# A change to a kernel

A Trainium2 kernel in Tile. Each change is traced through the code before it is run; then its result is given, and at the end why.

## The inputs

From the reference program:

~~~python
D_MODEL = 1024
BATCH = 1
SEQ = 512
DEPTH = 1
CHUNK = 64
Q_BLOCK = 128
MEM_LEN = 256
HEAD_DIM = 64
BR_W = 512
N_BRANCH = 4
A_HEADS = BR_W // (2 * HEAD_DIM)
F_HEADS = BR_W // HEAD_DIM
CONV_W = BR_W
CONV_K = 31
SC_W = BR_W
SC_K = 3
IN_COLS = 3 * BR_W + (3 * BR_W + F_HEADS) + 2 * CONV_W + 3 * SC_W
X_HEADS = 4
X_HEAD_DIM = 128
X_W = X_HEADS * X_HEAD_DIM
D_FF = 2816
FFN_K = 3
EPS = 1e-6
kernel_name = "hybrid_parallel_gated_streaming_encoder"
_drawn_inputs = setup_inputs
def setup_inputs(seed: int = 0) -> dict:
    key = jax.random.key(seed)
    ks = iter(jax.random.split(key, 48))
    L, D = DEPTH, D_MODEL
    def nrm(shape, scale):
        return jax.random.normal(next(ks), shape, jnp.float32) * scale
    def gain(shape):
        return 1.0 + nrm(shape, 0.05)
    return {
        "x": nrm((BATCH, SEQ, D), 1.0),
        "mem": nrm((BATCH, MEM_LEN, D), 1.0),
        "norm_mix_pre": gain((L, D)),
        "norm_mix_post": gain((L, D)),
        "w_in": nrm((L, D, IN_COLS), D ** -0.5),
        "b_fgt": 2.0 + nrm((L, F_HEADS), 0.1),
        "lam_q1": nrm((L, HEAD_DIM), 0.1),
        "lam_k1": nrm((L, HEAD_DIM), 0.1),
        "lam_q2": nrm((L, HEAD_DIM), 0.1),
        "lam_k2": nrm((L, HEAD_DIM), 0.1),
        "diff_norm": gain((L, 2 * HEAD_DIM)),
        "b_glu": nrm((L, 2 * CONV_W), 0.02),
        "conv_dw": nrm((L, CONV_K, CONV_W), CONV_K ** -0.5),
        "conv_dw_b": nrm((L, CONV_W), 0.02),
        "conv_ln_g": gain((L, CONV_W)),
        "conv_ln_b": nrm((L, CONV_W), 0.02),
        "sc_w": nrm((L, SC_K, SC_W), SC_K ** -0.5),
        "w_branch": nrm((L, N_BRANCH, BR_W, D), BR_W ** -0.5),
        "w_gate": nrm((L, D, N_BRANCH * D), D ** -0.5),
        "b_gate": nrm((L, N_BRANCH * D), 0.02),
        "w_out": nrm((L, D, D), D ** -0.5),
        "norm_x_pre": gain((L, D)),
        "norm_x_post": gain((L, D)),
        "norm_mem": gain((L, D)),
        "w_xq": nrm((L, D, X_W), D ** -0.5),
        "w_xkv": nrm((L, D, 2 * X_W), D ** -0.5),
        "w_xo": nrm((L, X_W, D), X_W ** -0.5),
        "norm_ffn_pre": gain((L, D)),
        "norm_ffn_post": gain((L, D)),
        "w_up": nrm((L, D, 2 * D_FF), D ** -0.5),
        "ffn_dw": nrm((L, FFN_K, 2 * D_FF), FFN_K ** -0.5),
        "ffn_dw_b": nrm((L, 2 * D_FF), 0.02),
        "w_down": nrm((L, D_FF, D), D_FF ** -0.5),
    }
def setup_inputs(seed=0):
    import zlib
    import numpy as np
    out = dict(_drawn_inputs(seed))
    spreads = {}
    factors = {'b_fgt': 40.664,
     'lam_q1': 200.0,
     'lam_k2': 200.0,
     'b_glu': 7.569,
     'conv_dw_b': 4.499,
     'conv_ln_g': 2.99,
     'conv_ln_b': 8.0,
     'b_gate': 8.0,
     'ffn_dw_b': 4.171,
     'diff_norm': 3.879,
     'lam_k1': 8.0}
    for name, (base, spread) in spreads.items():
        noise = np.random.default_rng([zlib.crc32(name.encode()), seed]).standard_normal(out[name].shape)
        drawn = base * np.exp(spread * noise) if base else spread * noise
        out[name] = __import__('jax').numpy.asarray(drawn.astype(out[name].dtype))
    for name, factor in factors.items():
        out[name] = (out[name] * factor).astype(out[name].dtype)
    return out
~~~

## The kernel

This version passes the check below. Parts that the changes do not touch are left out, as marked.

~~~python
import math
from collections import deque
from contextlib import ExitStack
from types import SimpleNamespace
import concourse.bass as bass
import concourse.tile as tile
from concourse import mybir
from concourse._compat import with_exitstack
F32 = mybir.dt.float32
F32R = mybir.dt.float32r
AF = mybir.ActivationFunctionType
ALU = mybir.AluOpType
AX = mybir.AxisListType
PSUM = bass.MemoryType.PSUM
DRAM = bass.MemoryType.DRAM
P = 128
S = 512
D = 1024
NT = S // P
NK = D // P
BR = 512
HD = 64
MEM = 256
DFF = 2816
NF = DFF // P
EPS = 1e-6
# ... lines 27 to 32 stand in the diff
O_AQ, O_AK, O_AV, O_FQ, O_FK, O_FV, O_FG = 0, 512, 1024, 1536, 2048, 2560, 3072
O_CA, O_CG, O_SX, O_SB, O_SC = 3080, 3592, 4104, 4616, 5128
class Background:
    def __init__(self, rate, width):
        self.queue, self.rate, self.width = [], rate, width
        self.clock = self.last = self.credit = 0.0
    def add(self, gen, name):
        self.queue.append([name, gen, 0.0])
    def step(self, task):
        try:
            cost, wait = next(task[1])
        except StopIteration:
            self.queue.remove(task)
            return 0.0
        task[2] = self.clock + wait
        return cost
    def tick(self):
        self.credit = min(self.credit + (self.clock - self.last) * self.rate, 4.0)
        self.last = self.clock
        for task in list(self.queue[:self.width]):
            while self.credit > 0 and task in self.queue and task[2] <= self.clock:
                self.credit -= self.step(task)
    def drain(self, name, done=lambda: False):
        while not done() and any(t[0] == name for t in self.queue):
            for task in [t for t in self.queue if t[0] == name][:self.width]:
                self.step(task)
@with_exitstack
def hybrid_layer(ctx: ExitStack, tc: tile.TileContext, a: dict, out: bass.AP):
    nc = tc.nc
    V, A, G, PE, SP = nc.vector, nc.scalar, nc.gpsimd, nc.tensor, nc.sync
    gp = ctx.enter_context(tc.tile_pool(name="g", bufs=1))
    psum = ctx.enter_context(tc.tile_pool(name="ps", bufs=4, space=PSUM))
    dram = ctx.enter_context(tc.tile_pool(name="dr", bufs=1, space=DRAM))
    turn_of = SimpleNamespace(n=0, shared=True)
# ... lines 67 to 76 left out
    w_up, w_down = a["w_up"][0], a["w_down"][0]
    ident = gp.tile([P, P], F32, name="ident")
    G.memset(ident, 0.0)
    G.affine_select(out=ident, in_=ident, pattern=[[-1, P]], compare_op=ALU.not_equal, fill=1.0,
                    base=0, channel_multiplier=1)
    nhalf = gp.tile([P, 8], F32, name="nhalf")
    G.memset(nhalf[:, :4], -0.5)
    G.memset(nhalf[:, 4:], EPS)
# ... lines 85 to 104 left out
    def weights_tile(kind):
        i = w_used[kind]
        w_used[kind] += 1
        return w_tiles.pop((kind, i), None) or gp.tile([P, WB], F32R, tag=f"{kind}{i % 4}", name=kind)
    def split(ps, hi, lo, scale=None):
        if scale is None:
            A.copy(hi, ps)
            V.tensor_tensor(lo, ps, hi.bitcast(F32), ALU.subtract)
        else:
            A.activation(hi, ps, AF.Copy if isinstance(scale, float) else AF.Identity, scale=scale)
            V.scalar_tensor_tensor(lo, ps, scale, hi.bitcast(F32), ALU.mult, ALU.subtract)
    def same(ins):
        return ins
    def load_raw(src, shape, order=same, more=False):
        n = int(math.prod(shape[1:]))
        if more:
# ... lines 121 to 123 left out
            raw = ns.xr.pop(0)
            ns.xr.append(raw)
# ... lines 126 to 128 left out
        order(SP.dma_start(t.rearrange("p (k c) -> p k c", k=shape[1]) if len(shape) == 3 else t, src))
        return raw, shape
    def split_weights(raw, shape, low=V, order=same, shift=0):
# ... lines 132 to 139 left out
        low.tensor_tensor(lo, raw[:, :n], hi.bitcast(F32), ALU.subtract)
# ... lines 141 to 146 left out
    def run_blocks(jobs, ahead=3):
        jobs = iter(jobs)
        pending = []
        def fetch():
            while True:
                job = next(jobs, None)
                if job is None:
                    return
                if job[1] is None:
                    pending.append((job[0]() if callable(job[0]) else job[0] or (), job[2]))
                else:
                    pending.append((load_weights(*job[:2], *job[3:]), job[2]))
                if job[0] is not None:
                    return
        for _ in range(ahead):
            fetch()
        while pending:
            if pending[0][0]:
                fetch()
            w, body = pending.pop(0)
# ... lines 167 to 185 left out
    def by_pass(ps, w, act, sl):
        hi, lo = w
        nk = hi.shape[1]
        for h in range(2):
            ks = range(h * nk // 2, (h + 1) * nk // 2)
            for i, (w_p, x_p) in enumerate(((hi, act[0]), (lo, act[0]), (hi, act[1]))):
                for k in ks:
                    matmul(ps[:, sl], w_p[:, k, :], x_p[:, k, sl], i == k == 0, i == 2 and k == nk - 1)
    def rstd_of(pool, parts, n=1, late=False):
        m = pool.tile([P, n], F32, tag="st_m", name="st_m", bufs=4)
        r = pool.tile([P, n], F32, tag="st_r", name="st_r", bufs=4)
        G.tensor_tensor(m, parts[0], eps[:, :n], ALU.add)
        for i, part in enumerate(parts[1:], 2):
            (V if late and i == len(parts) else G).tensor_tensor(m, m, part, ALU.add)
        G.tensor_tensor(r, m, nhalf[:, :n], ALU.pow)
        return r
    def normed(pool, x_t, gain, y_t, ends=None):
        ms = pool.tile([P, 1], F32, tag="st_s", name="st_s", bufs=4)
        A.activation(y_t, x_t, AF.Square, scale=1.0 / math.sqrt(D), accum_out=ms)
        r = rstd_of(pool, [ms])
        n = D // len(gain)
        for i, g in enumerate(gain):
            end = V.scalar_tensor_tensor(y_t[:, i * n:(i + 1) * n], x_t[:, i * n:(i + 1) * n], r, g, ALU.mult, ALU.mult)
        if ends is not None:
            ends.append(end.ins)
# ... lines 211 to 221 left out
    def new_ht():
        if ht_tiles:
            return ht_tiles.pop(0), ht_tiles.pop(0)
# ... lines 225 to 242 left out
    gain_src = m2bp.tile([1, D], F32, tag="y8b", name="gain_src", bufs=2)
    keep(A.dma_start(gain_src, a["norm_mix_pre"]))
    gain_row = m1p.tile([P, D], F32, tag="pth", name="gain_row", bufs=2)
    keep(G.memset(gain_row[:, 512:], 0.0))
# ... lines 247 to 253 left out
    xs = m1p.tile([P, NT, D], F32, tag="v", name="xs")
    space(m1p, "gap11", LINE - 64)
    for t in range(2):
        keep(SP.dma_start(xs[:, t], x_d[t * P:(t + 1) * P, :]))
    raw_a = [e4() for _ in range(2)]
    mask_a = gp.tile([P, S], F32, name="mask_a")
    G.memset(mask_a, 0.0)
    G.memset(mask_a[0:HD, S - HD:S], BIG)
    for i in range(2):
        keep(SP.dma_start(blocks4(raw_a[i]), first_cols(O_CA, 4 * i)[0]))
    raw_g = [load_raw(*first_cols(O_CG, 4 * i), keep) for i in range(2)]
    for t in range(2, NT):
        keep(SP.dma_start(xs[:, t], x_d[t * P:(t + 1) * P, :]))
# ... lines 267 to 280 left out
    for i, plan in enumerate(plans):
        r_t = m1p.tile([P, P], F32, tag="fbias" if i == 2 else "ck", name=f"rows{i}", bufs=2)
        n = 0
        for name, src, cnt in plan:
            tc.keep_in_program_order(SP.dma_start(r_t[n:n + cnt, :], src))
            where[name] = (i, n)
            n += cnt
        rows.append((r_t, n))
    gain = [bank("sc"), bank("sc")]
    glu = [bank("mm") for _ in range(2)]
    def busy(n):
        keep(PE.matmul(glu[0][:, :n], ones, rest[:, 0, :n], start=True, stop=True))
    for _ in range(3):
# ... lines 294 to 297 left out
    for t in range(2):
        y_t = m1p.tile([P, D], F32, tag="ptl", name="nt", bufs=2)
        parts = [m1p.tile([P, 1], F32, tag=f"st_s{i}", name=f"st_s{i}", bufs=2) for i in range(2)]
        keep(A.activation(y_t[:, :512], xs[:, t, :512], AF.Square, scale=1.0 / math.sqrt(D), accum_out=parts[0]))
        keep(V.tensor_tensor_reduce(y_t[:, 512:], xs[:, t, 512:], xs[:, t, 512:], scale=1.0 / D, scalar=0.0,
                                    op0=ALU.mult, op1=ALU.add, accum_out=parts[1]))
        y01.append(y_t)
        m = m1p.tile([P, 1], F32, tag="st_m", name="st_m", bufs=4)
        r01.append(m1p.tile([P, 1], F32, tag="st_r", name="st_r", bufs=4))
        keep(V.scalar_tensor_tensor(m, parts[1], EPS, parts[0], ALU.add, ALU.add))
        keep(G.tensor_tensor(r01[t], m, nhalf[:, :1], ALU.pow))
    for _ in range(3):
        busy(256)
    wa = [m1p.tile([P, 6 * S], F32R, tag="qk", name="wa", bufs=2)[:, HALF_SHIFT:HALF_SHIFT + 4 * S].rearrange(
        "p (a b) -> p a b", a=4) for _ in range(2)]
# ... lines 313 to 316 left out
    def low_a(i, h):
        keep(G.tensor_tensor(wa[i][:, 2 + h], raw_a[i][:, h], wa[i][:, h].bitcast(F32), ALU.subtract))
# ... lines 319 to 330 left out
    def low(t, half):
        keep(V.tensor_tensor(place(t, half, 1), turned[t, half].rearrange("p (k c) -> p k c", k=4),
                             place(t, half, 0).bitcast(F32), ALU.subtract))
# ... lines 334 to 369 left out
    casts = []
    w_g = [split_weights(*raw, V, lambda ins: casts.append(keep(ins)), HALF_SHIFT) for raw in raw_g]
    glu.extend(bank("av") for _ in range(2))
    for i in range(2):
        for p in range(3):
            first_half(i, p, w_g[i], glu[2:])
            if p == 2 - 2 * i:
                with tc.issue_after(casts[-1].ins):
                    y_t = normed(m1p, xs[:, 2 + i], gain, m1p.tile([P, D], F32, tag="ptl", name="nt", bufs=2))
                to_channels(y_t, ht, 2 + i)
    def pc(name, j=0, n=1):
        i, base = where[name]
        return par[i][:, base + j:base + j + n]
    def to_columns():
        for i, (r_t, n) in enumerate(rows):
            ps = bank("tr")
            transpose(ps[:, :n], r_t[:n, :], n)
            t = gp.tile([P, P], F32, name=f"par{i}")
            V.tensor_copy(t[:, :n], ps[:, :n])
            par.append(t)
    def scaled(name, n, factor):
        t = small[f"s_{name}"]
        V.tensor_scalar(t, pc(name, 0, n), factor, None, ALU.mult)
        return t
    half = {}
    def finish_init():
        to_columns()
        half["glu"] = scaled("b_glu", 8, 0.5)
        half["gate"] = scaled("b_gate", 32, 0.5)
        half["ln_g"] = scaled("ln_g", 4, 0.5)
        half["ln_b"] = scaled("ln_b", 4, 0.5)
        half["dn"] = scaled("dn", 1, 1.0 - LAMBDA_INIT)
    lam, bfg = small["lam"], small["bfg"]
    class Sums:
# ... lines 404 to 423 stand in the diff
            return {(0, 0): (self.w[rows[0], :S], t2), (0, 1): (t1, t3), (1, 0): (self.w[rows[1], :],),
                    (1, 1): (n4,)}[phase, job]
    def load_parts(raw, parts):
        c = 0
        for x in parts:
            SP.dma_start(raw[:, c:c + x.shape[1]], x)
            c += x.shape[1]
    def activation_sums(x, z, eng):
        eng.tensor_tensor(x[:, 2], x[:, 1], z[:, 1], ALU.add)
        eng.tensor_tensor(x[:, 3], x[:, 0], x[:, 1], ALU.subtract)
        eng.tensor_tensor(x[:, 1], x[:, 2], x[:, 0], ALU.subtract)
        eng.tensor_tensor(z[:, 2], z[:, 0], x[:, 1], ALU.subtract)
    SEVEN = {(0, 0): (("M1", 0), ("M6", 1)), (0, 1): (("M5", 2), ("M7", 3)),
             (1, 0): (("M2", 0), ("M3", 2)), (1, 1): (("M4", 1),)}
    def seven_banks(phase):
        names = (("M2", "sc"), ("M3", "tr"), ("M4", "mm")) if phase else (("M1", "sc"), ("M6", "tr"), ("M5", "mm"),
                                                                         ("M7", "av"))
        return {name: [bank(tag) for _ in range(2)] for name, tag in names}
    def y8(dtype=F32R):
        return m2p.tile([P, 4, S], dtype, tag="y8", name="y8", bufs=2)
    def y8b(dtype=F32R):
        return m2bp.tile([P, 4, S], dtype, tag="y8b", name="y8b", bufs=2)
    acc = [m2p.tile([P, S], F32, tag=f"acc{m}", name=f"acc{m}") for m in range(NK)]
    y = {}
    def taps(dst, src, w, n):
        for k in range(n - 1):
            s = n - 1 - k
            ins = V.scalar_tensor_tensor(dst[:, s:], src[:, :S - s], w(k), dst[:, s:], ALU.mult, ALU.add)
        return ins
    conv_u, conv_y = y8(F32), y8(F32)
    def c_jobs():
        st = {}
        def done(j, part, ps):
            if part == 0:
# ... lines 458 to 460 left out
            e = st.pop(j)
# ... lines 462 to 485 left out
    def lam_task():
        keep(G.dma_start(bfg, a["b_fgt"][0].partition_broadcast(P)))
        e = e4()
        vec = e[:, 0, :6 * HD].rearrange("p (i c) -> p i c", i=6)
        for i in range(2):
            G.dma_start(vec[:, i, :], a[f"lam_q{i + 1}"][0].partition_broadcast(P))
            G.dma_start(vec[:, 2 + i, :], a[f"lam_k{i + 1}"][0].partition_broadcast(P))
# ... lines 493 to 496 left out
        V.tensor_tensor(lam, prods[:, 0:1], prods[:, 1:2], ALU.subtract)
# ... lines 498 to 501 left out
    def conv_task(j):
# ... lines 503 to 507 left out
        for k in range(n - 1):
# ... lines 509 to 511 left out
            if k == n - 2:
                conv_ends.append(ins.ins)
# ... lines 514 to 516 left out
    def turn(dst, src, n, between, name, blocks_first=False):
        t = dram.tile([P, n * P], F32, name=name)
# ... lines 519 to 523 left out
        G.dma_start(t, between)
        yield 0.0, 4.0
        form = t.rearrange("(i r) (b x) -> b r i x", r=32, b=4)
        for b in range(4):
            G.dma_start(dst[b * 32:b * 32 + 32].rearrange("r (i x) -> r i x", i=4), form[b])
        yield 0.0, 5.0
    def conv_norm_task():
        xn = m1p.tile([P, 6, S], F32, tag="qk", name="xn", bufs=2)
        tok, chan = (dram.tile([P, NT * S], F32, name=n) for n in ("conv_tok", "conv_chan"))
        yield 0.0, 2.0
        while len(conv_ends) < 4:
# ... lines 535 to 539 left out
        G.dma_start(tok, conv_u.rearrange("p j c -> p (j c)"))
        yield 0.0, 4.0
        form = tok.rearrange("(a r) (b x) -> b r a x", r=32, b=4)
        for b in range(4):
            G.dma_start(xn[b * 32:b * 32 + 32, :4], form[b])
# ... lines 545 to 547 left out
        for t in range(NT):
# ... lines 549 to 553 left out
            V.tensor_scalar(tokens[:, t], tokens[:, t], mv[:, 0:1], r, ALU.subtract, ALU.mult)
# ... lines 555 to 558 left out
        G.dma_start(chan, conv_y.rearrange("p j c -> p (j c)"))
        yield 0.0, 4.0
        while "d" in y:
# ... lines 562 to 564 left out
        for a_ in range(4):
            G.dma_start(xn[a_ * 32:a_ * 32 + 32], form[a_])
# ... lines 567 to 569 left out
        y["c"] = (y8(), y8())
        for j in range(4):
            after = ((O_AQ, 0), (O_AK, 0), (O_AQ, 1), (O_AK, 1))[j]
            while after not in qk_ends:
# ... lines 574 to 607 left out
    def v_jobs(c0, dst):
        st = {}
        for kb in range(4):
            def body(hi, lo, kb=kb):
                if kb == 0:
                    st["ps"] = [bank() for _ in range(NT)]
                if kb == 3:
                    v = m1p.tile([P, 2, NT, BR], F32R, tag="v", name="v")
                    dst.append((v[:, 0], v[:, 1]))
# ... lines 617 to 625 left out
    def qk_jobs(cq, ck, j, then, tag=None):
        st = {}
        rows = (slice(0, HD), slice(HD, P))
        def body_q(hi, lo):
            qk = st["qk"] = m1p.tile([P, 6, S], F32R, tag="qk", name="qk", bufs=2)
            for c, r in enumerate(rows):
                G.memset(qk[rows[1 - c], 4 + c].bitcast(F32), 0.0)
            ps = bank(tag)
            channel_major(ps, (hi, lo), ht)
            for c, r in enumerate(rows):
                copy = A.copy(qk[r, c], ps[r])
                low = V.tensor_tensor(qk[rows[1 - c], c], ps[r], qk[r, c].bitcast(F32), ALU.subtract)
            qk_ends[cq, j] = copy.ins, low.ins
        def body_k(hi, lo):
# ... lines 640 to 642 left out
            for c, r in enumerate(rows):
                A.copy(qk[r, 2 + c], ps[r])
                copy = A.copy(qk[rows[1 - c], 2 + c], ps[r])
                low = V.tensor_tensor(qk[r, 4 + c], ps[r], qk[r, 2 + c].bitcast(F32), ALU.subtract)
            qk_ends[ck, j] = copy.ins, low.ins
            then(qk)
# ... lines 649 to 660 left out
    def values(ps, terms, pt, half):
        n = 2 * half + 2
        for kt in range(n):
            q0 = P if kt == n - 1 else 0
            passes = terms(kt)
            for i, (v, p) in enumerate(passes):
# ... lines 667 to 674 left out
    def a_task(h, qk, v):
        es, pt, av = {}, None, None
        for step in range(6):
# ... lines 678 to 683 left out
            if 1 <= step <= 4:
                if step in (1, 3):
                    pt = pt_tiles()
                to_keys_major(es.pop(step - 1)[:, 0], step, pt[0], pt[1], (step - 1) % 2)
                cost += 0.1 + 0.15 * step
            if step < 4:
# ... lines 690 to 706 left out
                V.scalar_tensor_tensor(e[:, 0, :w], e[:, 0, :w], st[:, 6:7], e[:, 1, :w], ALU.mult,
                                       ALU.subtract)
# ... lines 709 to 716 left out
        yield from turn(x, o, NT, sq, f"head_tok{h}")
# ... lines 718 to 727 left out
        yield from turn(o, x, NT, sq, f"head_chan{h}", True)
        heads_at[h] = "turned"
        while h == 3 and (O_FK, 1) not in qk_ends:
# ... lines 731 to 740 left out
    crows = dram.tile([8, S], F32, name="crows")
    cq = small["cq"].rearrange("p (t h) -> p t h", t=NT)
    def vf_jobs(dst):
        ps, held = {}, []
        groups = ((0, 256), (256, 520))
        def products(kb, tokens):
            hi, lo = held[kb]
            for t in tokens:
                sl = slice(t * P, (t + 1) * P)
                for k in range(2):
                    kk = kb * 2 + k
                    for g, (c0, c1) in enumerate(groups):
                        mm3(ps[t, g][:, :c1 - c0], ht[0][:, kk, sl], ht[1][:, kk, sl], hi[:, k, c0:c1],
                            lo[:, k, c0:c1], kk == 0, kk == NK - 1)
        def done(t):
            for g in range(2):
                hs = slice(4 * g, 4 * g + 4)
                split(ps[t, g][:, :256].rearrange("p (h c) -> p h c", h=4), dst[0][:, t, hs, 0], dst[0][:, t, hs, 1])
            V.tensor_copy(dst[1][:, t], ps[t, 1][:, 256:264])
        for kb in range(4):
            def body(hi, lo, kb=kb):
                held.append((hi, lo))
                if kb == 0:
                    ps.update({(t, g): bank(("mm", "sc")[g]) for t in range(2) for g in range(2)})
                if kb == 3:
                    bg.drain("a3", lambda: heads_at[3] == "values")
                products(kb, (0, 1))
                if kb < 3:
                    return
                dst.append(m1p.tile([P, NT, 8, 2, HD], F32R, tag="v", name="v"))
                dst.append(small["fz_raw"].rearrange("p (t h) -> p t h", t=NT))
                done(0)
                done(1)
                bg.tick()
                for t in range(2, 4):
                    ps.update({(t, g): bank((("av", "tr"), ("mm", "sc"))[t - 2][g]) for g in range(2)})
                    for b in range(4):
                        products(b, (t,))
                        if b % 2:
                            bg.tick()
                    done(t)
                forget_gates(dst[1])
            yield *cols(w_in, O_FV, BR + 8, kb * 2, 2), body
    def forget_gates(z_raw):
# ... lines 785 to 793 left out
        V.tensor_tensor(z, z, d, ALU.subtract)
        V.tensor_scalar(d, u, -1.0, None, ALU.add)
        V.tensor_tensor(d, e, d, ALU.subtract)
        V.reciprocal(u, u)
        V.tensor_tensor(d, d, u, ALU.mult)
        V.tensor_tensor(z, z, d, ALU.subtract)
        row = e4()
        rz = e4()
        G.memset(rz[:8, 1], 1.0)
# ... lines 803 to 807 left out
        G.dma_start(crows, row[:8, 0])
# ... lines 809 to 813 left out
    def f_task(p, qk, v):
        f_steps[p] = 0
        while f_steps[p - 1] < 4:
            yield 0.0, 0.5
        ck = []
        for j in range(2):
            t = m1p.tile([P, S], F32, tag="ck", name="ck", bufs=2)
            G.dma_start(t, crows[2 * p + j:2 * p + j + 1, :].rearrange("a s -> (a s)").partition_broadcast(P))
            ck.append(t)
        yield 0.0, 2.0
        while p == 0 and ((O_FK, 1) not in qk_ends or heads_at[3] != "done"):
            yield 0.0, 0.5
        es, pts, av = {}, None, None
        for step in range(6):
# ... lines 828 to 833 left out
            while step == 1 and f_steps[p - 1] < 6:
# ... lines 835 to 837 left out
            if 1 <= step <= 4:
                if step in (1, 3):
                    pts = [pt_tiles() for _ in range(2)]
                e = es.pop(step - 1)
# ... lines 842 to 844 left out
            if step < 4:
# ... lines 846 to 848 left out
                for j in range(2):
                    head = 2 * p + j
                    bias = m1p.tile([P, S], F32, tag="fbias", name="fbias", bufs=2)
                    G.tensor_scalar(bias[:, :w], ck[j][:, :w], -1.0, cq[:, qt, head:head + 1],
                                    ALU.mult, ALU.add)
                    G.affine_select(out=bias[:, w - P:w], in_=bias[:, w - P:w], pattern=[[-1, P]],
# ... lines 855 to 870 left out
        if "f" not in y:
            y["f"] = (y8(), y8())
        e = e4()
        for j in range(2):
            A.copy(e[0:HD, j], av[j][HD:P])
            V.tensor_tensor(e[j * HD:(j + 1) * HD, 0], av[j][0:HD], e[0:HD, j], ALU.add)
        split(e[:, 0], y["f"][0][:, p], y["f"][1][:, p])
        yield 1.8, 0.0
    first_branch = 3
    def gate_blocks(n, key, dst=lambda m: acc[m], last=None):
        for m0 in range(0, NK, 2):
            st = {}
            def body_g(hi, lo, m, st=st):
                ps = bank()
                channel_major(ps, (hi, lo), ht)
                e = m2p.tile([P, S], F32, tag="ge", name="ge", bufs=2)
                A.activation(e, ps, AF.Tanh, bias=half["gate"][:, n * 8 + m:n * 8 + m + 1], scale=0.5)
                st[m] = e
            def body_b(hi, lo, m0=m0, st=st):
                for i in range(2):
                    m = m0 + i
                    ps = bank()
                    channel_major(ps, (hi[:, :, i * P:(i + 1) * P], lo[:, :, i * P:(i + 1) * P]), y[key])
                    e = st[m]
                    if n == first_branch:
                        V.scalar_tensor_tensor(acc[m], e, 1.0, ps, ALU.add, ALU.mult)
                    else:
                        V.scalar_tensor_tensor(e, e, 1.0, ps, ALU.add, ALU.mult)
                        V.tensor_tensor(dst(m), acc[m], e, ALU.add)
                    if last is not None:
                        last(m)
            for i in range(2):
                yield *cols(w_gate, n * D + (m0 + i) * P), lambda hi, lo, m=m0 + i, f=body_g: f(hi, lo, m)
            yield *cols(w_branch[n], m0 * P, 2 * P, 0, 4), body_b
    va, vf = [], []
    ns = SimpleNamespace()
    def then(f):
# ... lines 908 to 913 stand in the diff
        yield from d_jobs()
        yield then(lambda: bg.add(conv_norm_task(), "conv"))
        wide = m1p.tile([P, NT, D], F32, tag="v", name="wide")
        free = iter([wide[:, i] for i in (0, 1, 2, 3) * 2])
        ns.out_sums = out_sums = Sums(w_out, NK // 2, lambda: next(free), SP, "out_sums")
        steps = {5: (out_sums.load, 0), 6: (out_sums.load, 1), 9: (out_sums.add, 0), 10: (out_sums.store, 0),
                 11: (out_sums.add, 1)}
        for i, job in enumerate(gate_blocks(3, "d")):
            yield job
            if i in steps:
                yield then(lambda f=steps[i]: f[0](f[1]))
        yield then(lambda: y.pop("d"))
        vj = v_jobs(O_AV, va)
        yield then(lambda: (out_sums.store(1), out_sums.load(2), out_sums.load(3)) and None)
        for f, q in ((out_sums.add, 2), (out_sums.add, 3)):
            yield next(vj)
            yield then(lambda f=f, q=q: f(q))
            yield then(lambda q=q: out_sums.store(q))
        yield from vj
        gc = gate_blocks(2, "c")
        for h, n in enumerate((0, 2, 4, 6)):
            yield from qk_jobs(O_AQ, O_AK, h, lambda qk, h=h: bg.add(a_task(h, qk, va), "a3" if h == 3 else "a"))
            if n == 0:
                yield share(False)
            if n:
                yield then(lambda: bg.drain("conv"))
            for _ in range(n):
# ... lines 941 to 952 stand in the diff
        yield then(lambda: bg.drain("f"))
    def new_pool(name, right):
        if right:
            tc.swap_default_side()
        pool = tc.tile_pool(name=name, bufs=1, reuse_waits="tile")
        handle = pool.__enter__()
        if right:
            tc.swap_default_side()
        return pool, handle
    def close(pool):
        pool.__exit__(None, None, None)
    def stage(tag, name):
        return ns.xm.tile([P, D], F32, tag=tag, name=name)
    def open_last_branch():
        close(m1)
        close(m2b)
        ns.xm_, ns.xm = new_pool("xm", True)
        ns.mt = (ns.xm.tile([P, NK, MEM], F32R, tag="mth", name="mth"),
                 ns.xm.tile([P, NK, MEM], F32R, tag="mtl", name="mtl"))
        ns.kx = (ns.xm.tile([P, 4, MEM], F32R, name="kxh"), ns.xm.tile([P, 4, MEM], F32R, name="kxl"))
        ns.gain = stage("s0", "g_mem")
        G.dma_start(ns.gain, a["norm_mem"][0].partition_broadcast(P))
        bg.add(mem_task(), "mem")
        ns.mix_, ns.mixp = new_pool("mix", True)
        ns.mix, ns.mix_parts, ns.wide = {}, {}, None
        qa = [mix_tile("qa0", 4)]
        hl = [[mix_tile(f"m{i}{q}", 4, F32R) for i in range(2)] for q in range(NK // 2)]
        qa.append(mix_tile("qa1", 4))
        ns.mix_a, ns.mix_b, ns.mix_hl = qa, mix_tile("qb", 12), hl
    def mix_tile(tag, n, dtype=F32):
        return ns.mixp.tile([P, n, S // 2], dtype, tag=tag, name="mix")
    def mix_place(m):
        if m % 2 == 0:
            q = m // 2
            ns.mix[q] = (ns.mix_a.pop(0) if ns.mix_a else mix_tile(f"qa{q % 2}", 4)), ns.mix_b[:, 3 * q:3 * q + 3]
        return ns.mix[m // 2][m % 2][:, 0:2].rearrange("p a b -> p (a b)")
    def mix_done(m):
# ... lines 990 to 997 left out
        ns.mix_parts[phase, q] = hi, lo
    def mem_task():
        for t in range(2):
            m_t = stage("s1", "m_t")
            G.dma_start(m_t, mem_d[t * P:(t + 1) * P, :])
# ... lines 1003 to 1006 left out
            yield from turn(y_t, y_t, NK, m_t, f"mem_chan{t}")
# ... lines 1008 to 1019 left out
    def vx_jobs():
        st = {}
        for kb in range(4):
            def body(hi, lo, kb=kb):
                if kb == 0:
                    st["ps"] = [bank() for _ in range(2)]
# ... lines 1026 to 1037 left out
    def last_branch_jobs():
        yield then(open_last_branch)
        gf = gate_blocks(1, "f", mix_place, mix_done)
        yield next(gf)
        yield next(gf)
        yield share(True)
        yield from gf
    def half_norm(ps, gain, dst, i):
# ... lines 1046 to 1048 left out
        A.activation(junk, ps, AF.Square, scale=1.0 / math.sqrt(D), accum_out=ms)
        V.tensor_tensor(dst[:, sl], ps, gain[:, sl], ALU.mult)
        return ms
    def norm_task(t, ms, scaled, src, gain, act):
# ... lines 1053 to 1058 left out
        else:
            SP.dma_start(ns.kept[t * P:(t + 1) * P, :], ns.out[t])
        y_t = normed(ns.work, ns.out[t], [gain], ns.work.tile([P, D], F32, tag="nt", name="nt", bufs=2), ns.normed)
# ... lines 1062 to 1069 left out
    def load_x(t):
        if t < NT:
            ns.x[t] = ns.work.tile([P, D], F32, tag="xin", name="xin", bufs=2)
            G.dma_start(ns.x[t], x_d[t * P:(t + 1) * P, :])
    def open_mix_out():
        close(m2)
        ns.res_, resp = new_pool("res", False)
        ns.xr, ns.normed = None, []
        ns.res = resp
        ns.out = [resp.tile([P, D], F32, name=f"res{t}") for t in range(NT)]
        ns.work_, ns.work = new_pool("work", False)
        ns.mix_u = ns.work.tile([P, 2, S], F32, tag="mix_u", name="mix_u")
        ns.wide = gp.tile([P, NK // 2, D], F32, tag="hth", name="wide")
        ns.post, ns.pre = stage("s0", "g_post"), stage("s1", "g_pre")
        G.dma_start(ns.post, a["norm_mix_post"][0].partition_broadcast(P))
        G.dma_start(ns.pre, a["norm_x_pre"][0].partition_broadcast(P))
        ns.x = {}
        load_x(0)
        load_x(1)
    def mix_out_jobs():
# ... lines 1090 to 1093 left out
        raws, banks, held, ms = [], {}, [], {}
        cuts = [slice(i * S, (i + 1) * S) for i in range(2)]
        def load(n):
            while len(raws) < min(n, len(jobs)):
                phase, q, job = jobs[len(raws)]
                if ns.wide is None:
                    raw = gp.tile([P, WB], F32, tag="wr", name="wr", bufs=2)[:, :D]
                else:
                    raw = ns.wide[:, len(raws) % 4]
                parts = ns.out_sums.parts(phase, job, q)
                load_parts(raw, parts + ns.out_sums.parts(phase, job, q + 1) if len(parts) == 1 and job else parts)
                raws.append(raw)
        def weights(n):
            phase, q, job = jobs[n]
            load(n + 1 if ns.wide is None else n + 3)
            hi, lo = weights_tile("wh")[:, :D], weights_tile("wl")[:, :D]
            split(raws[n], hi, lo)
            return [(hi[:, c], lo[:, c]) for c in cuts],
        def products(n, ws, name=None, tokens=range(2)):
            phase, q, job = jobs[n]
            todo = [(m, a, q, w) for (m, a), w in zip(SEVEN[phase, job], ws)]
            if (phase, job) == (1, 1):
                todo = [(m, a, q + i, w) for m, a, *_ in todo for i, w in enumerate(ws)]
# ... lines 1117 to 1124 left out
        def square(t, i, x):
            ms[t, i] = ns.work.tile([P, 1], F32, tag=f"pm{i}", name=f"pm{i}", bufs=4)
            junk = ns.work.tile([P, 512], F32, tag="junk", name="junk", bufs=2)
            A.activation(junk, x, AF.Square, scale=1.0 / math.sqrt(D), accum_out=ms[t, i])
# ... lines 1129 to 1145 left out
        def ends():
            for name, t, token, i in (("M2", 0, 0, 0), ("M3", 0, 0, 1), ("M2", 1, 1, 0), ("M3", 1, 1, 1),
                                      ("M4", 0, 2, 0), ("M4", 1, 3, 0)):
                for n, ws in held:
# ... lines 1150 to 1159 left out
        def body(n, ws):
# ... lines 1161 to 1163 left out
            if n >= len(jobs) - 3:
                held.append((n, ws))
# ... lines 1166 to 1178 left out
        ns.xp_, ns.xp = new_pool("xp", True)
        ns.xq = (ns.xp.tile([P, 4, S], F32R, tag="xqh", name="xqh"), ns.xp.tile([P, 4, S], F32R, tag="xql", name="xql"))
        ns.plain = None
        ns.pt = {}
        ns.xp_gap = True
    def cross_task(h, half):
# ... lines 1185 to 1201 left out
        while half == 1 and (h, 0) in ns.pt:
# ... lines 1203 to 1209 left out
        ns.pt[h, half] = pt
# ... lines 1211 to 1213 left out
    def xq_jobs():
        held = []
        for h in range(4):
            def body(hi, lo, h=h):
                held.append((hi, lo))
                def part(h, half):
                    sl = slice(half * 256, (half + 1) * 256)
                    ps = bank()
                    (channel_major if h else by_pass)(ps, held[h], ns.hx, sl)
# ... lines 1223 to 1233 left out
    def cross_values(half):
        bg.drain(f"x{half}")
        for j in range(2):
            ps = bank()
            for i in range(2):
                h = 2 * j + i
                pt = ns.pt.pop((h, half))
# ... lines 1241 to 1248 left out
    def open_cross_out():
        ns.ox = (ns.xm.tile([P, 4, S], F32R, tag="mth", name="oxh"),
                 ns.xm.tile([P, 4, S], F32R, tag="mtl", name="oxl"))
        ns.post, ns.pre = stage("s0", "g_post2"), stage("s1", "g_pre2")
        G.dma_start(ns.post, a["norm_x_post"][0].partition_broadcast(P))
        G.dma_start(ns.pre, a["norm_ffn_pre"][0].partition_broadcast(P))
        ns.hf = new_ht()
        ns.kept = dram.tile([S, D], F32, name="kept")
    def cross_out_jobs():
        held = []
        for b in range(4):
            def body(hi, lo, b=b):
                held.append((hi, lo))
                if b < 3:
                    return
                for t in range(NT):
# ... lines 1265 to 1267 left out
                    ms, o = [], ns.work.tile([P, D], F32, tag="xin", name="o", bufs=2)
                    for half in range(2):
                        ps = bank()
                        for k in range(4):
                            wh, wl = held[half * 2 + k // 2]
                            mm3(ps, ns.ox[0][:, k, sl], ns.ox[1][:, k, sl], wh[:, k % 2], wl[:, k % 2],
                                k == 0, k == 3)
                        ms.append(half_norm(ps, ns.post, o, half))
# ... lines 1276 to 1279 left out
    def open_ffn():
# ... lines 1281 to 1285 left out
        ns.fp_, ns.fp = new_pool("ffn", False)
        ns.work = ns.fp
        ns.quart = [quart(q) for q in range(NF // 2 - 1)]
# ... lines 1289 to 1292 left out
    def ring(dtype=F32, name="dw"):
        return ns.fp.tile([P, D], dtype, tag="dw", name=name, bufs=7)
    def token_terms():
        b11, b12, b21, b22 = (ns.plain[k][:, :, i * S // 2:(i + 1) * S // 2] for k in range(2) for i in range(2))
        ns.terms = t1, t2, t3, t4 = [term_tile(i) for i in range(4)]
        V.tensor_tensor(t1, b12, b11, ALU.subtract)
        V.tensor_tensor(t2, b22, t1, ALU.subtract)
        V.tensor_tensor(t3, b22, b12, ALU.subtract)
        V.tensor_tensor(t4, b21, t2, ALU.subtract)
    def split_terms():
        for i, places in enumerate(((4, 5), (6, 7), (0, 1), (2, None))):
# ... lines 1304 to 1306 left out
    def quart_sums(n, behind):
        if ns.quart_sums is None:
            ns.quart_terms, ns.quart_sums = [], []
        for q in range(len(ns.quart_sums), min(n, NF // 2)):
            x = ns.quart[q]
            if q < 10:
                if q % 2 == 0:
                    ns.quart_terms.append(term_tile((3, 6, 7, 0, 1)[q // 2]))
                two = ns.quart_terms[q // 2][:, q % 2 * 2:q % 2 * 2 + 2]
            else:
                two = ns.fp.tile([P, S], F32, tag="s4", name="two").rearrange("p (a b) -> p a b", a=2)
            with tc.issue_after(behind):
                V.tensor_tensor(two[:, 0], x[:, 1], x[:, 3], ALU.add)
                V.tensor_tensor(two[:, 1], x[:, 0], x[:, 1], ALU.subtract)
            V.tensor_tensor(x[:, 1], two[:, 0], x[:, 0], ALU.subtract)
            ns.quart_sums.append(two.rearrange("p a b -> p (a b)"))
    def quart(q, dtype=F32):
        return ns.fp.tile([P, 4, S // 2], dtype, tag=f"qa{q}", name="qa")
    def up_jobs():
        st, held = {}, []
        seven = SEVEN_AT
        raws = {}
        def first_and_taps(c, j, i, src):
            ch = i * NF + j
            st["first"] = A.activation(c[:, i], src, AF.Identity, bias=pc("fb", ch), scale=pc("fdw2", ch)).ins
            st["taps"] = taps(c[:, i], src, lambda k: pc("fdw01", k * 44 + ch), 3).ins
        def gated(c, j):
            if j == NF - 2:
                ns.quart.append(quart(j // 2))
            A.activation(c[:, 0], c[:, 0], AF.Silu)
            V.tensor_tensor(ns.quart[j // 2][:, j % 2 * 2:j % 2 * 2 + 2].rearrange("p a b -> p (a b)"), c[:, 0],
                            c[:, 1], ALU.mult)
        def done(j, i, ps):
            if i == 0:
                st[j] = ns.fp.tile([P, 2, S], F32, tag="c", name="c", bufs=2)
            first_and_taps(st[j], j, i, ps)
# ... lines 1343 to 1352 stand in the diff
                    yield ns.sums.load, q + 2
        steps = sums()
        ns.quart_sums = None
        def step(n=1):
            for _ in range(n):
                f, q = next(steps, (None, None))
                if f == ns.sums.add:
                    with tc.issue_after(st["taps"]):
                        f(q)
                elif f is not None:
                    f(q)
        def half_sums(ps, w, ks):
            hi, lo = w
            for k in ks:
                mm3(ps, hi[:, k], lo[:, k], ns.hf[0][:, k], ns.hf[1][:, k], k == 0, k == NK - 1)
        def plain(j, i):
            return cols(w_up, i * DFF + j * P)
        def load_pair(j):
            if j in seven:
                raws[j] = [ring(name="wg"), ring(name="wv")]
                for i, raw in enumerate(raws[j]):
                    SP.dma_start(raw.rearrange("p (k c) -> p k c", k=NK), plain(j, i)[0])
        def seven_jobs(j):
            n, tok = j + 1, [slice(i * S // 2, (i + 1) * S // 2) for i in range(2)]
            w, x, kept = {}, {}, {}
            old = lambda k, t: [h[:, 4 * k:4 * k + 4, tok[t]] for h in ns.hf]
            def weights(name, raw):
                hi, lo = split_weights(raw, [P, NK, P], V, same, HALF_SHIFT)
                for i, m in enumerate(name):
                    w[m] = hi[:, 4 * i:4 * i + 4], lo[:, 4 * i:4 * i + 4]
                return ()
            def product(ps, name, b, first=True):
                hi, lo = w[name]
                for k in range(4):
                    for i, (w_p, x_p) in enumerate(((hi, b[0]), (hi, b[1]), (lo, b[0]))):
                        matmul(ps[:, :S // 2], w_p[:, k], x_p[:, k], first and i == k == 0, i == 2 and k == 3,
                               not first)
            def add(dst, ps):
                V.tensor_tensor(dst, dst, ps[:, :S // 2], ALU.add)
            def first_weights():
                g, v = raws[j]
                su, s4 = kept["su"], kept["s4"] = ring(name="su"), ns.fp.tile([P, S], F32, tag="s4", name="s4")
# ... lines 1395 to 1397 left out
                V.tensor_tensor(su[:, S:], su[:, :S], g[:, :S], ALU.subtract)
                V.tensor_tensor(v[:, :S], g[:, :S], v[:, :S], ALU.subtract)
                V.tensor_tensor(s4, g[:, S:], su[:, S:], ALU.subtract)
# ... lines 1401 to 1405 left out
            def third_weights():
                weights(("S3", "A22"), raws.pop(j)[1])
# ... lines 1408 to 1412 left out
            def first(_):
# ... lines 1414 to 1423 left out
            def second(_):
# ... lines 1425 to 1427 left out
            def third(_):
# ... lines 1429 to 1455 left out
        def plain_jobs(j):
            for i in range(2):
                def body(hi, lo, i=i):
# ... lines 1459 to 1475 left out
                    held.append((j, i, ps, (hi, lo)))
                    if (j, i) == (1, 1):
                        open_ffn()
                        for m, n, ps, w in held:
# ... lines 1480 to 1484 left out
        while j < NF:
            yield from (seven_jobs if j in seven else plain_jobs)(j)
            j += 2 if j in seven else 1
        for f, q in steps:
            yield then(lambda f=f, q=q: f(q))
    def down_jobs():
        pairs, hold, half = NF // 2, 4, S
        order = [(phase, q) for phase in range(2) for q in range(pairs)]
        raws, parts, held, banks = [], {}, [], {}
        def load(n):
            while len(raws) < min(n, 2 * len(order)):
                (phase, q), job = order[len(raws) // 2], len(raws) % 2
                raw = ring()
                load_parts(raw, ns.sums.parts(phase, job, q))
                raws.append(raw)
        def split_to(hi, lo, x):
            A.copy(hi, x)
            parts["low"] = V.tensor_tensor(lo, x, hi.bitcast(F32), ALU.subtract).ins
        def load_post():
            ns.post = term_tile(5).rearrange("p a b -> p (a b)")
            G.dma_start(ns.post, a["norm_ffn_post"][0].partition_broadcast(P))
        def reload():
            ns.out = [term_tile(t).rearrange("p a b -> p (a b)") for t in range(NT)]
            for t in range(NT):
                SP.dma_start(ns.out[t], ns.kept[t * P:(t + 1) * P, :])
        def activations(phase, q):
            if (phase, q) == (0, 0):
                hi, lo = (gp.tile([P, WB], F32R, tag="wr", name="wr", bufs=2) for _ in range(2))
            elif (phase, q) == (1, pairs - 1):
                hi, lo = (ns.fp.tile([P, D], F32R, tag=f"qa{i}", name="a3") for i in range(2))
            else:
# ... lines 1516 to 1519 left out
                hi, lo = slot[:, :D], slot[:, D:]
# ... lines 1521 to 1523 left out
            if phase:
                new = ns.fp.tile([P, S], F32, tag="s4l", name="one")[:, :S // 2]
                V.tensor_tensor(new, x[:, 2], x[:, 1], ALU.subtract)
# ... lines 1527 to 1533 left out
        def weights(phase, q, job):
            n = 2 * (phase * pairs + q) + job
            load(n + 3)
# ... lines 1537 to 1539 left out
            if (phase, job) == (1, 1):
                both = ns.fp.tile([P, D], F32R, tag=f"qa{q - 1}", name="n4") if q else ring(F32R, "n4")
# ... lines 1542 to 1544 left out
            if (phase, q) == (1, pairs - 1):
                hi, lo = (ring(F32R, "dwr") for _ in range(2))
            else:
                hi, lo = weights_tile("wh")[:, :D], weights_tile("wl")[:, :D]
# ... lines 1549 to 1558 left out
        def square(x, i, pieces=1):
            n, ms = S // pieces, []
            for c in range(pieces):
                ms.append(ns.fp.tile([P, 1], F32, tag=f"pm{i}", name=f"pm{i}", bufs=4))
                A.activation(ns.fp.tile([P, S], F32, tag="s4h", name="junk")[:, :n], x[:, c * n:(c + 1) * n], AF.Square,
                             scale=1.0 / math.sqrt(D), accum_out=ms[c])
# ... lines 1565 to 1567 left out
        def middle(job):
            if job == 0:
                m1 = gp.tile([P, WB], F32, tag="wr", name="wr", bufs=2)
                parts["m1"] = m1[:, :D].rearrange("p (t c) -> p t c", t=2)
# ... lines 1572 to 1595 left out
        def finish(t, halves, r):
            for i in halves:
                o = halves[i]
                n = S // 2 if (t, i) == (1, 1) else S
                for c in range(0, S, n):
                    d = slice(i * S + c, i * S + c + n)
                    V.scalar_tensor_tensor(o[:, c:c + n], o[:, c:c + n], r, ns.out[t][:, d], ALU.mult, ALU.add)
                    (A if n < S and c else SP).dma_start(out[t * P:(t + 1) * P, d], o[:, c:c + n])
                yield
        def ends():
            m1, u, z7, z = (parts[n] for n in ("m1", "u", "z7", "z"))
            waiting = None
            def whole(name, t, x, pieces=1):
                for c in range(pieces):
                    cut = slice(c * S // pieces, (c + 1) * S // pieces)
                    ps = bank("av") if c else None
                    for q, job, ws in held:
# ... lines 1613 to 1617 left out
                    else:
                        V.tensor_tensor(x, x, banks[name][t], ALU.add)
                        if pieces == 2:
                            next(waiting)
                return x
            spare = [ring(name="o") for _ in range(2)]
            spare.append(gp.tile([P, WB], F32, tag="wr", name="wr", bufs=2)[:, :D])
            with tc.manual_schedule(engines={e.engine for e in (PE, V, A, G)}):
# ... lines 1626 to 1639 left out
        def body(phase, q, job, ws):
# ... lines 1641 to 1648 left out
            if phase and q >= pairs - hold:
                held.append((q, job, ws))
# ... lines 1651 to 1662 left out
    def all_jobs():
        yield from mixer_jobs()
        yield from last_branch_jobs()
        yield then(lambda: bg.drain("mem"))
        yield then(open_mix_out)
        yield from mix_out_jobs()
        yield from kx_jobs()
        yield from vx_jobs()
        yield then(open_cross)
        yield from xq_jobs()
        yield then(open_cross_out)
        yield from cross_out_jobs()
        yield from up_jobs()
        yield from down_jobs()
# ... lines 1677 to 1679 left out
_INS = ['x', 'mem', 'norm_mix_pre', 'norm_mix_post', 'w_in', 'b_fgt', 'lam_q1', 'lam_k1', 'lam_q2', 'lam_k2',
        'diff_norm', 'b_glu', 'conv_dw', 'conv_dw_b', 'conv_ln_g', 'conv_ln_b', 'sc_w', 'w_branch', 'w_gate',
        'b_gate', 'w_out', 'norm_x_pre', 'norm_x_post', 'norm_mem', 'w_xq', 'w_xkv', 'w_xo', 'norm_ffn_pre',
        'norm_ffn_post', 'w_up', 'ffn_dw', 'ffn_dw_b', 'w_down']
def kernel(**inputs):
# ... lines 1685 to 1687 left out
    from concourse import mybir as _mybir
    from concourse.bass_utils import run_bass_kernel_spmd as _run
# ... lines 1690 to 1695 left out
    out = nc.dram_tensor("out_0", (1, S, D), _mybir.dt.float32, kind="ExternalOutput").ap()
# ... lines 1697 to 1700 left out
~~~

## The check

Each version is built for the chip and then run in the instruction-level simulator with its race detector on. The run must end, and the outputs must be finite and agree with the reference within bounds. A version can fail by a data race, a semaphore race, a deadlock, NaN or inf, wrong values, a read of memory that it has not written, or a refusal by the build. The simulator fills memory that was never written with NaN and refuses most reads of bytes that still belong to an earlier tile. Tile gives a tile its slot at its first write; tiles of one tag take their slots in the order in which the code first writes them, while other ready work may be reordered; a deadlock over slots is found when the kernel is built.

## Change 1, to the kernel above

~~~diff
--- before.py
+++ after.py
@@ -27,6 +27,7 @@
 WB = 2 * 520
 LINE = 256
 HALF_SHIFT = 16
+EARLY = 2
 SEVEN_AT = (4, 6, 8, 10, 12, 14, 16, 19)
 BIG = -float(2.0 ** 100)
 LAMBDA_INIT = 0.8 - 0.6 * math.exp(-0.3 * 0)
@@ -404,20 +405,23 @@
         def __init__(self, w, pairs, tile, queue, name):
             self.w, self.tile, self.queue, self.held = w, tile, queue, {}
             self.pairs, self.dram = pairs, dram.tile([pairs * P, 2 * D], F32, name=name)
-        def load(self, q):
+        def load(self, q, halves=(0, 1)):
             if q < self.pairs:
-                self.held[q] = [self.tile() for _ in range(2)]
-                for i, x in enumerate(self.held[q]):
+                for i in halves:
+                    x = self.tile()
+                    self.held.setdefault(q, []).append(x)
                     self.queue.dma_start(x, self.w[(2 * q + i) * P:(2 * q + i + 1) * P, :])
-        def add(self, q):
+        def add(self, q, halves=(0, 1)):
             (b11, b12), (b21, b22) = ((x[:, :S], x[:, S:]) for x in self.held[q])
-            V.tensor_tensor(b22, b22, b12, ALU.subtract)
-            V.tensor_tensor(b12, b12, b11, ALU.subtract)
-            V.tensor_tensor(b11, b22, b11, ALU.add)
-            V.tensor_tensor(b21, b21, b11, ALU.subtract)
-        def store(self, q):
-            for i, x in enumerate(self.held.pop(q)):
-                self.queue.dma_start(self.dram[q * P:(q + 1) * P, i * D:(i + 1) * D], x)
+            if 0 in halves:
+                V.tensor_tensor(b22, b22, b12, ALU.subtract)
+                V.tensor_tensor(b12, b12, b11, ALU.subtract)
+            if 1 in halves:
+                V.tensor_tensor(b11, b22, b11, ALU.add)
+                V.tensor_tensor(b21, b21, b11, ALU.subtract)
+        def store(self, q, halves=(0, 1)):
+            for i in halves:
+                self.queue.dma_start(self.dram[q * P:(q + 1) * P, i * D:(i + 1) * D], self.held[q][i])
         def parts(self, phase, job, q):
             rows = [slice((2 * q + i) * P, (2 * q + i + 1) * P) for i in range(2)]
             t2, t1, n4, t3 = (self.dram[q * P:(q + 1) * P, i * S:(i + 1) * S] for i in range(4))
@@ -908,6 +912,16 @@
         return None, None, f
     def kv_blocks(p):
         return qk_jobs(O_FQ, O_FK, p, lambda qk: bg.add(f_task(p, qk, vf), "f"), None if p else "av")
+    def down_early():
+        own = y8(F32).rearrange("p a b -> p (a b)")
+        tiles = iter([own[:, i * D:(i + 1) * D] for i in range(2)] * EARLY)
+        f = ns.sums = Sums(w_down, NF // 2, lambda: next(tiles), SP, "sums")
+        for q in range(EARLY):
+            for g, halves in ((f.load, (0,)), (f.load, (1,)), (None, ()), (f.add, (0,)), (f.add, (1,)), (f.store, (0,)),
+                              (f.store, (1,)), (None, ())):
+                yield then(lambda g=g, q=q, halves=halves: g and g(q, halves) and None)
+        while True:
+            yield then(lambda: None)
     def mixer_jobs():
         yield from c_jobs()
         yield then(lambda: bg.add(lam_task(), "lam"))
@@ -941,12 +955,19 @@
                 yield next(gc)
         yield then(lambda: bg.drain("a"))
         yield then(lambda: bg.drain("a3", lambda: heads_at.get(3) in (3, "values")))
-        yield from vf_jobs(vf)
+        early = down_early()
+        for job in vf_jobs(vf):
+            yield job
+            yield next(early)
         yield then(lambda: bg.drain("a3", lambda: heads_at[3] == "turned"))
-        yield from kv_blocks(0)
+        for job in kv_blocks(0):
+            yield job
+            yield next(early)
         ga = gate_blocks(0, "a")
         for p in range(1, 4):
-            yield from kv_blocks(p)
+            for job in kv_blocks(p):
+                yield job
+                yield next(early)
             yield then(lambda: bg.drain("a3"))
             for _ in range(4):
                 yield next(ga)
@@ -1343,10 +1364,10 @@
             if i == 1:
                 gated(st[j], j)
         def sums():
-            ns.sums = Sums(w_down, NF // 2, lambda: ring(name="wp"), G, "sums")
-            yield ns.sums.load, 0
-            yield ns.sums.load, 1
-            for q in range(NF // 2):
+            ns.sums.tile, ns.sums.queue = lambda: ring(name="wp"), G
+            yield ns.sums.load, EARLY
+            yield ns.sums.load, EARLY + 1
+            for q in range(EARLY, NF // 2):
                 yield ns.sums.add, q
                 yield ns.sums.store, q
                 if q + 2 < NF // 2:
~~~

### Trace

1. The diff, hunk by hunk.
- Hunk 1: constant `EARLY = 2`.
- Hunk 2: `Sums.load`, `add` and `store` take `halves`. `load` appends to `held[q]`, and `store` no longer pops.
- Hunk 3: generator `down_early`. It takes one more tile of tag `y8` (`m2p`, `bufs=2`) named `own`, and builds `ns.sums` with its DRAM tile `sums` on queue `SP`.
- Hunk 4: `next(early)` is yielded after each job of `vf_jobs` and of `kv_blocks(0..3)`.
- Hunk 5: `sums()` in `up_jobs` reuses `ns.sums`, switches to `ring` and `G`, and starts at `q = 2`.

2. Do the defaults keep `out_sums` unchanged? With `halves=(0, 1)`, `load` calls `self.tile()` twice and issues the same two DMAs. `add` issues the same four VectorE instructions in the same order. `store` reads `held[q][0]` and `held[q][1]`. Each `q` is loaded once, so the missing pop only leaves Python references behind. This closes.

3. Shapes and engines. `own` is [128, 4, 512] F32, viewed as [128, 2048], 8 KiB per partition. Its halves are [128, 1024] each. A row block of `w_down` is [128, 1024] F32, so the DMA casts nothing and is legal on `SP`. The four `tensor_tensor` instructions have SBUF operands that all start at partition 0. `tiles` holds 4 entries, and 2 pairs × 2 loads consume exactly 4. `q = 0, 1` read rows 0 to 511 of 2816.

4. Are all early steps reached? `down_early` yields 8 × 2 = 16 steps.
- `vf_jobs` yields 4 jobs.
- `qk_jobs` has `body_q` and `body_k`; its yields are left out. Two per call gives 8 for four calls, so 12 steps in all.
- Steps 1 to 8 finish `q = 0`. Steps 9 and 10 load `q = 1`, step 11 is empty, and step 12 is `add(1, (0,))`.
- `store(1, ...)` comes at steps 14 and 15, which would need 15 jobs.

The lines after `next(ga)` in the loop are not printed, and no further `next(early)` is shown in the diff. If the count is 12, rows 128 to 255 of the DRAM tile `sums` are never written, and `down_jobs` reads them through `ns.sums.parts(0, 0, 1)` as `t2`. This fault is open and depends on the unseen yield count. Three yields per call would give 16 exactly, which matches 16 steps.

5. The ring `y8`: list its users before `own`.
- `conv_u, conv_y = y8(F32), y8(F32)` hold both slots first.
- `y["c"] = (y8(), y8())` in `conv_norm_task` takes them next.
- `y["f"] = (y8(), y8())` comes in `f_task`.
- The creation of `y["d"]` and `y["a"]` is left out. The separate ring `y8b` exists in `m2bp`, which `open_last_branch` closes with `close(m2b)` before the `"f"` gate blocks. `conv_norm_task` has `while "d" in y` before reloading `xn`.

The question is which tiles of `y8` are live when `own` is first written.

6. Is `y["c"]` finished by then? `gc = gate_blocks(2, "c")` yields 3 jobs for each of 4 values of `m0`, 12 in all. The loop consumes 0 + 2 + 4 + 6 = 12. So every reader of `y["c"]` is written before `vf_jobs`, and both slots become free once those matmuls end. The first write of `own` is step 1, after the first `vf_jobs` body. It waits only on earlier work, so no cycle arises there.

7. Does `y["a"]` sit in `y8`? Its readers, `ga`, run interleaved with `kv_blocks(1..3)`, four jobs per `p`, until after `kv_blocks(3)`. In the same stretch `f_task(0)`, added at the end of `kv_blocks(0)`, writes `split(e[:, 0], y["f"][0][:, p], y["f"][1][:, p])`. The printed tags show `y8` carrying c and then f, with `y8b` left for the alternate branches. Heads 0 to 2 are drained with `bg.drain("a")` while `y["c"]` is still being read by the last `gc` jobs. Four live tiles cannot share two slots, so `y["a"]` likely lies outside `y8`. Hence one slot goes to `own` and one stays free.

8. Can `y["f"]` get both slots? `y["f"][0]` is first written by `A.copy(hi, ps)` and takes the free slot. `y["f"][1]` is first written by `V.tensor_tensor(lo, ps, hi...)` and needs the slot of `own`. That slot is released only after every access to `own`. The outcome turns on whether the last access to `own` is traced before or after this write and, if after, on whether that access depends on the write.
- `f_task(0)` is added in `body_k` of `kv_blocks(0)`, after step 5 to 7 of `early`.
- It waits for `(O_FK, 1) in qk_ends` and `heads_at[3] == "done"`, so its six steps begin only after `body_k` of `kv_blocks(1)`, at about step 8 to 10.
- `qk` has `bufs=2`: `kv_blocks(2)` takes the slot held for `f_task(0)`. The passing kernel therefore needs the reads of `f_task(0)` on that tile done by then.
- With 2 yields per call, steps 9 and 10 (loads) fall in `kv_blocks(2)` and step 12, an add on VectorE, follows `body_k` of `p = 3`.
- With 3 yields per call, the adds (steps 12 and 13) fall in `kv_blocks(2)` and the stores (14, 15) in `kv_blocks(3)`.

In both cases accesses to `own` are traced after four `ga` jobs of `p = 1`, during which `f_task(0)` may finish.

9. Is that a cycle? The later accesses to `own` depend only on the `w_down` loads, the earlier adds and the stores, none of which needs `y["f"]`. Tile may reorder ready work of other tags, and `own` was first written before `y["f"][1]`. The scheduler can issue the remaining loads, adds and stores of `own`, release it, and then grant the slot. No tile-slot wait lies on that path, since all steps reuse `own` itself. The weight loads on `SP` carry no `keep` in these steps. The deadlock suspicion closes on the independence of `own`'s chain.

10. Reuse within `own`. `load(1)` overwrites halves that `store(0)` reads. Both are accesses to one tile, so Tile orders the write after the read. `add(q, (0,))` unpacks both entries of `held[q]`, and both loads come two steps earlier. The DRAM tile `sums` is written on `SP` and later on `G` in disjoint rows, and is read through `load_parts` under the same name.

11. The step count again, since it decides the verdict. In `run_blocks`, `fetch` treats `job[1] is None` as a job for which it does not call `load_weights`. `qk_jobs` defines `body_q` and `body_k` only in the printed lines, and `then(qk)` is called inside `body_k`, not yielded. Lines 649 to 660 also hold the helpers `scores` and `to_keys_major` used by `a_task`, leaving room for about two yields. `vf_jobs` prints one yield in `range(4)`. That gives 4 + 4 × 2 = 12. The hunk's context after the loop shows `bg.drain("a3")`, the `ga` jobs, and finally `bg.drain("f")`; no line exhausts `early`. Steps 13 to 16 are then never generated.

12. Consequence. `sums()` starts at `EARLY = 2`, so pair 1 is never stored. In `down_jobs`, `load` reaches `order[1] = (0, 1)` and copies `t2 = dram[128:256, 0:512]` beside valid `w_down` rows. Those bytes were never written. The simulator fills them with NaN, and the DMA into `raw` reads them.

13. Weighing. No race or slot cycle was found in steps 7 to 10. The missing store of pair 1 holds on every schedule if `qk_jobs` yields two jobs, which the printed bodies indicate. The read is of never-written DRAM, not of an earlier tile's bytes, so it meets the NaN fill. The forecast is NaN reaching the down projection and the output, with a refused read as the second possibility.

Verdict before the run: it produces NaN or inf (chance of passing: 14 in 100).

### Result

The version produced NaN or inf.

~~~text
NonfiniteError: sums_2921 has 65536 nan elements, 100%
~~~

## Trying a fix

Step 12 found it: pair 1 of `sums` is never stored. The 65536 NaN elements of `sums_2921` are its `t2`, 128 rows by `S` = 512. The `ga` loop stands idle beside `early`; advancing it there reaches the stores while `own` is still open.

~~~diff
--- before.py
+++ after.py
@@ -972,4 +972,5 @@
             for _ in range(4):
                 yield next(ga)
+                yield next(early)
         yield then(lambda: bg.drain("f"))
     def new_pool(name, right):
~~~

Twelve more advances give 24, against 15 needed. The last store of pair 1 is now handed out after the first `ga` job of `p = 2`, long before `close(m2)`. The main risk is that `y["f"][1]` waits for the slot of `own` while stores on `SP` are still to come. That chain needs nothing from `y["f"]`, and the failing version already built with accesses to `own` as late as `p = 3`, so a pass is likely. Chance of passing: 86 in 100.

The patched version passed the check.

The run confirms that the extra advances cure the fault and that the build grants every `y8` slot; the patched version was not run on a chip. The count of 24, and the place after the first `ga` job of `p = 2`, rest on two jobs per `qk_jobs` call, whose yields are left out. The early work is kept whole, with pair 1 finished among the `ga` jobs. A second `next(early)` per `vf_jobs` job would also reach both stores.

## Why change 1 failed

The rule comes from the code: every pair that `parts` names must be stored before `down_jobs` reads it. A generator passed to `next()` does only the steps that are asked for, and nothing drains `early` before `up_jobs` goes on at `q = EARLY`. In the passing kernel `for q in range(NF // 2)` stored all 11 pairs, and the closing `for f, q in steps` of `up_jobs` ran whatever was left.

A chip would be harmed too (not run), because those sums are never completed or stored and whatever the DRAM holds would enter the down projection as weights.

The trace in hindsight. Steps 4 and 11 decided it: 12 calls against stores at steps 14 and 15.

Step 7 is false in "drained with `bg.drain("a")` while `y["c"]` is still being read by the last `gc` jobs". That drain is yielded after all 12 `gc` jobs. Step 4 is false in "The lines after `next(ga)` in the loop are not printed": the hunk ends at line 952 with `yield next(ga)`, and the next line, `yield then(lambda: bg.drain("f"))`, is printed in the kernel. Step 11 is false for the same reason in giving `bg.drain("f")` as part of that hunk's context; its count does not rest on this. Step 10 is false in "both loads come two steps earlier": the first load comes three steps before `add(q, (0,))` and the second comes two, which is still the right order.

Step 11 guessed the contents of left-out lines ("also hold the helpers"), and step 7 inferred the tag of `y["a"]` from left-out lines.

The first result rules out three yields per call, since 16 steps would have stored pair 1. It settles step 9 for the build of the failing version, and the pass settles it for the patched version with both stores of pair 1 reached. The message names `sums` itself, so no run shows the passage of NaN into the down projection and the output that step 13 forecasts.

To carry over. When work moves into a generator that is advanced by `next()` between other jobs and padded with endless empty steps, count the calls against the position of its last real step. Check that every DRAM row read later is stored by a step that is reached.
